# A change to a kernel

A Trainium2 kernel in raw Bass. Each change is traced through the code before it is run; then its result is given, and at the end why.

## The inputs

From the reference program:

~~~python
D_MODEL = 1024
BATCH = 1
SEQ = 512
DEPTH = 2
GRID_W = 64
CTX_LEN = 256
EPS = 1e-6
A_HEADS = 4
A_QK_DIM = 64
A_V_DIM = 2 * A_QK_DIM
B_HEADS = 8
B_HEAD_DIM = 64
A_Q_W = A_HEADS * 2 * A_QK_DIM
A_V_W = A_HEADS * A_V_DIM
B_W = B_HEADS * B_HEAD_DIM
ATTN_SPLITS = [A_Q_W, 2 * A_Q_W, 2 * A_Q_W + A_V_W, 2 * A_Q_W + A_V_W + B_W, 2 * A_Q_W + A_V_W + 2 * B_W]
ATTN_IN_W = 2 * A_Q_W + A_V_W + 3 * B_W
ATTN_OUT_W = A_V_W + B_W
Q_BLOCK = 128
NA_ROWS = 8
NA_COLS = 16
ROPE_BASE = 10000.0
CHUNK = 128
C_GROUPS = 8
C_WIDTH = D_MODEL
C_GROUP_W = C_WIDTH // C_GROUPS
PEER_HEADS = 8
N_KEYS = 128
N_EXPERTS = N_KEYS * N_KEYS
PEER_KEY_DIM = 256
PEER_HALF = PEER_KEY_DIM // 2
PEER_TOPK = 16
PEER_BLOCK = 128
N_ATTN_LAYERS = (DEPTH + 1) // 2
N_CHUNK_LAYERS = DEPTH // 2
kernel_name = "hybrid_diffattn_natten_chunkgmlp_peer_prefix"
_drawn_inputs = setup_inputs
def setup_inputs(seed: int = 0) -> dict:
    key = jax.random.key(seed)
    ks = jax.random.split(key, 26)
    D = D_MODEL
    La, Lc = N_ATTN_LAYERS, N_CHUNK_LAYERS
    def nrm(k, shape, s):
        return jax.random.normal(k, shape, jnp.float32) * s
    return {
        "x": nrm(ks[0], (BATCH, SEQ, D), 1.0),
        "c": nrm(ks[1], (BATCH, D), 1.0),
        "ctx": nrm(ks[2], (BATCH, CTX_LEN, D), 1.0),
        "c_ctx": nrm(ks[3], (D,), 1.0),
        "w_mod": nrm(ks[4], (DEPTH, D, 6 * D), D ** -0.5),
        "b_mod": nrm(ks[5], (DEPTH, 6 * D), 0.02),
        "attn_w_in": nrm(ks[6], (La, D, ATTN_IN_W), D ** -0.5),
        "attn_w_out": nrm(ks[7], (La, ATTN_OUT_W, D), ATTN_OUT_W ** -0.5),
        "lambda_q1": nrm(ks[8], (La, A_QK_DIM), 0.1),
        "lambda_k1": nrm(ks[9], (La, A_QK_DIM), 0.1),
        "lambda_q2": nrm(ks[10], (La, A_QK_DIM), 0.1),
        "lambda_k2": nrm(ks[11], (La, A_QK_DIM), 0.1),
        "subln_g": 1.0 + nrm(ks[12], (La, A_V_DIM), 0.05),
        "na_rpb": nrm(ks[13], (La, B_HEADS, 2 * NA_ROWS - 1, 2 * NA_COLS - 1), 0.5),
        "chunk_w_in": nrm(ks[14], (Lc, D, 2 * C_WIDTH), D ** -0.5),
        "chunk_b_in": nrm(ks[15], (Lc, 2 * C_WIDTH), 0.02),
        "chunk_ln_g": 1.0 + nrm(ks[16], (Lc, C_WIDTH), 0.05),
        "chunk_ln_b": nrm(ks[17], (Lc, C_WIDTH), 0.02),
        "chunk_w_s": nrm(ks[18], (Lc, C_GROUPS, CHUNK, CHUNK), CHUNK ** -0.5),
        "chunk_b_s": 1.0 + nrm(ks[19], (Lc, C_GROUPS, CHUNK), 0.05),
        "chunk_w_out": nrm(ks[20], (Lc, C_WIDTH, D), C_WIDTH ** -0.5),
        "peer_w_query": nrm(ks[21], (DEPTH, D, PEER_HEADS * PEER_KEY_DIM), D ** -0.5),
        "peer_sub_keys": nrm(ks[22], (DEPTH, PEER_HEADS, 2, N_KEYS, PEER_HALF), PEER_HALF ** -0.5),
        "peer_u": nrm(ks[23], (DEPTH, N_EXPERTS, D), D ** -0.5),
        "peer_v": nrm(ks[24], (DEPTH, N_EXPERTS, D), PEER_HEADS ** -0.5),
        "final_norm_g": 1.0 + nrm(ks[25], (D,), 0.05),
    }
def setup_inputs(seed=0):
    import zlib
    import numpy as np
    out = dict(_drawn_inputs(seed))
    spreads = {}
    factors = {'lambda_k1': 5.891, 'lambda_q2': 6.397, 'chunk_b_in': 3.39, 'chunk_ln_b': 4.607}
    for name, (base, spread) in spreads.items():
        noise = np.random.default_rng([zlib.crc32(name.encode()), seed]).standard_normal(out[name].shape)
        drawn = base * np.exp(spread * noise) if base else spread * noise
        out[name] = jnp.asarray(drawn.astype(out[name].dtype))
    for name, factor in factors.items():
        out[name] = (out[name] * factor).astype(out[name].dtype)
    return out
~~~

## The kernel

This version passes the check below. Parts that the changes do not touch are left out, as marked.

~~~python
import math
from contextlib import ExitStack
import numpy as np
import concourse.bass as bass
from concourse import mybir
F32 = mybir.dt.float32
F32R = mybir.dt.float32r
BF16 = mybir.dt.bfloat16
F16 = mybir.dt.float16
U32 = mybir.dt.uint32
ACT = mybir.ActivationFunctionType
ALU = mybir.AluOpType
AX = mybir.AxisListType.X
P = 128
D = 1024
KT = D // P
T = 512
TT = T // P
# ... lines 19 to 26 left out
QK_SCALE = DH ** -0.5
LAM_INIT = 0.8 - 0.6 * math.exp(-0.3 * 0)
EPS = 1e-6
PH, NKEY, TOPK = 8, 128, 16
HP = 2 * PH
NE = NKEY * NKEY
DEPTH = 2
NEG = -3.0e38
MASKED = -1.0e30
RING = 3
PARTS = 4
TOK = 8
NB = P // TOK
# ... lines 40 to 52 stand in the diff
NCAND = FULL * TOPK + (TOPK - FULL) * SHORT
BASE = 17408
# ... lines 55 to 58 left out
class Chain:
    def __init__(self, eng, sem, start=0):
        self.eng, self.sem, self.n = eng, sem, start
    def __call__(self, ins):
        self.n = self.n + 1
        ins.then_inc(self.sem, 1)
        self.eng.wait_ge(self.sem, self.n)
def backbone(nc, a, out):
    with ExitStack() as ctx:
        def sb(name, kib, shape, dt=F32):
            return nc.alloc_sbuf_tensor_at(name, shape, dt, offset=BASE + int(kib * 1024))
        def sem(name):
            return ctx.enter_context(nc.semaphore(name))
# ... lines 72 to 74 left out
        ident = sb("ident", 17.25, [P, P])
        iota = sb("iota", 17.75, [P, P])
# ... lines 77 to 151 left out
        Uhi = [sb(f"Uhi{n}", 96 + 4 * n, [P, KT, P], F32R) for n in range(3)]
        qhi_first = [[sb(f"qhi{layer}_{n}", at, [P, KT, P], F32R) for n, at in enumerate(places)]
# ... lines 154 to 159 stand in the diff
        ohi = sb("ohi", 56, [P, KT, T], F32R)
        olo = sb("olo", 24, [P, KT, T], F32R)
# ... lines 162 to 165 left out
        mixhi = [[sb(f"mixhi{part}_{n}", at, [P, CW], F32R) for n, at in enumerate(places)]
                 for part, places in enumerate(((72, 74, 104, 106), (120, 122, 124, 126)))]
        keysT = sb("keysT", 198, [P, HP, NKEY])
        S = sb("S", 108, [P, HP, TT, NKEY])
        eq = sb("eq", 140, [P, PH, TOPK, TOPK])
        cand = sb("cand", 140, [P, 2, PH, NCAND])
        hot_hi = sb("hot_hi", 140, [P, 2, P // 2, NHI], F16)
        hot_lo = sb("hot_lo", 143, [P, P // 2, TOPK], F16)
        hot_at = sb("hot_at", 145, [P, P // 2, NHI], F16)
        Ahot = [sb(f"Ahot{n}", at, [P, 2, TOK, P], F16) for n, at in enumerate((148, 156, 180))]
        Bhot = [sb(f"Bhot{n}", at, [P, TOK, P], F16) for n, at in enumerate((154, 162, 186))]
        wpart = sb("wpart", 136, [P, 2, P], F16)
        wleft = sb("wleft", 137, [P, P])
        pick2 = sb("pick2", 137.5, [P, P], F16)
        iotah = sb("iotah", 139, [P, P], F16)
        G_st = [sb("G_st0", 24, [P, NKEY, CHT]), sb("G_st1", 164, [P, NKEY, CHT])]
        topv = sb("topv", 180, [P, PH, 2, TOPK])
        topi = sb("topi", 181, [P, PH, 2, TOPK], U32)
        candv = sb("candv", 182, [P, PH, TOPK])
# ... lines 185 to 187 left out
        zsum = sb("zsum", 185, [P, 2, PH])
        key1 = sb("key1", 185.5, [P, PH, TOPK])
        key1u = sb("key1u", 186, [P, 3, PH, TOPK], U32)
        pick = [sb(f"pick{r}", 187.5 + 2 * r, [P, 4, PH, TOPK]) for r in range(TT)]
        pickT = [sb(f"pickT{r}", 198 + 2 * r, [P, 4, P]) for r in range(TT)]
# ... lines 193 to 203 stand in the diff
        def scores_of(u):
            b = 3 * (u % 2)
            return ps[:, b:b + 3, :].rearrange("p b n -> p (b n)").rearrange("p (m k) -> p m k", m=2)
        turned = ps[:, 6, :]
        o_bank = ps[:, 7, 0:P]
        osums = ps[:, 7, P:P + HA * TT]
        NIN, NOUT, NQ, NGI = 6, 2, 4, 4
# ... lines 211 to 216 left out
        W_GIN = W_Q0 + NQ
# ... lines 218 to 221 left out
        slot_of, landed_by, before = [], [], []
        taken = [[] for _ in range(RING + 1)]
        for n, (kind, layer, c) in enumerate(chunks):
# ... lines 225 to 232 left out
        IN_BANKS = 6
# ... lines 234 to 243 left out
        def columns(c, f, x, xl):
            lo = ring_lo[slot_of[W_IN + c]]
            cols = slice(f * P, (f + 1) * P)
# ... lines 247 to 250 left out
        def tokens(c, x, xl, tt):
            lo = ring_lo[slot_of[W_IN + c]]
            cols = slice(tt * P, (tt + 1) * P)
# ... lines 254 to 257 left out
        for c, (name, dst) in enumerate((("rope", qaT), ("rope", kaT), ("v", va), ("copy", qbT), ("copy", kbT),
                                         ("v", vb))):
            if name == "v":
                for tt in range(KK):
                    x, xl, at = (xinhi, xinlo, tt) if tt < TT else (xchi, xclo, tt - TT)
# ... lines 263 to 289 left out
        modall_in = [sem(f"modall_in{c}") for c in range(2 * D // CW)]
        w_in = [sem(f"w_in{n}") for n in range(RING + 1)]
# ... lines 292 to 346 left out
        pick_ready = sem("pick_ready")
        pickT_out = sem("pickT_out")
        bias_used = sem("bias_used")
        bank_shared = sem("bank_shared")
        H_step = sem("H_step")
        pickT_mm = sem("pickT_mm")
        hot_ready = sem("hot_ready")
        G_mm = sem("G_mm")
# ... lines 355 to 360 stand in the diff
        mix_split = sem("mix_split")
        mix_used = sem("mix_used")
# ... lines 363 to 379 left out
        up_mm = sem("up_mm")
        H_ready = sem("H_ready")
        dn_mm = sem("dn_mm")
# ... lines 383 to 451 left out
        def hot_bank(half):
            return ps[:, 2 + half % 4, :]
        def down_bank(d):
# ... lines 455 to 461 stand in the diff
            kind, layer, c = chunks[n]
            if kind == "attn_in":
                return proj_mm, sum(job[0] <= c for job in in_jobs)
            if kind == "attn_out":
# ... lines 466 to 473 left out
        def _(sp):
# ... lines 475 to 477 left out
            sp.dma_start(ident[:, :], a["ident"]).then_inc(consts_in, 16)
            def load_chunk(n):
                if before[n] is not None:
                    sp.wait_ge(*chunk_used(before[n]))
                kind, layer, c = chunks[n]
                sp.dma_start(slots[n][:, :, :],
                             a[kind][layer].rearrange("(k p) n -> p k n", p=P)[:, :, c * CW:(c + 1) * CW]
                             ).then_inc(w_in[slot_of[n]], 16)
# ... lines 486 to 531 left out
            def load_V(layer, m):
                if m >= 3:
                    sp.wait_ge(V_split, layer * NT + m - 2)
                elif m == 2:
                    sp.wait_ge(up_mm, (layer + 1) * NT - 4)
                else:
                    sp.wait_ge(pick_ready, (layer + 1) * TT)
                sp.dma_start(Vraw[m % 3][:, :], a["V"][layer, m // 2, m % 2]).then_inc(V_in[m % 3], 16)
            def load_act(layer, m):
                if m >= 4:
                    sp.wait_ge(H_ready, layer * NT + m - 3)
                elif m == 0:
                    sp.wait_ge(pick_ready, (layer + 1) * TT)
# ... lines 545 to 551 stand in the diff
                elif q == 1:
                    sp.wait_ge(up_mm, (layer + 1) * NT)
# ... lines 554 to 556 left out
            def peer_loads(layer):
                def load_U(pair):
                    if pair >= 3:
                        sp.wait_ge(up_mm, layer * NT + 2 * (pair - 2))
                    sp.dma_start(Uraw[pair % 3][:, :, :], a["UT"][layer, pair]).then_inc(U_in[pair % 3], 16)
                def store_gates(c):
                    sp.wait_ge(G_out, (layer * NCHT + c + 1) * (CHT // 4))
# ... lines 564 to 577 left out
                for n in range(2):
                    sp.wait_ge(G_stored[n], 16 * (layer + 1) * NCHT // 2)
# ... lines 580 to 584 left out
                for m in range(NT):
                    if m + 3 < NT:
                        load_V(layer, m + 3)
                    if m + 4 < NT:
# ... lines 589 to 597 stand in the diff
                        sp.dma_start(wsT[:, :, :], a["w_sT"]).then_inc(gl_in, 16)
                        sp.dma_start(bvrow[:, :], a["bv"]).then_inc(gl_in, 16)
# ... lines 600 to 611 left out
        def _(act_e):
# ... lines 613 to 647 left out
            def split_mix(i0, i1):
                for i in range(i0, i1):
# ... lines 650 to 654 left out
                    nc.scalar.copy(mixhi_of(i)[:, :], slots[n][:, mix_row(i), :]).then_inc(mix_hi, 1)
            def row_to_sbuf(n):
                act_e.wait_ge(row_mm, n + 1)
                nc.scalar.copy(modrow[:, n, :], ps[0:2, n, :]).then_inc(row_out, 1)
# ... lines 659 to 664 left out
            def split_in(i):
# ... lines 666 to 670 left out
                nc.scalar.copy(inhi[i % 4][:, :], slots[n][:, i % KT, :]).then_inc(in_hi, 1)
# ... lines 672 to 677 left out
            for i in range(NIN * KT):
                if i % KT == KT - 1:
                    for kind, c, done, dst, bank in in_evict:
                        if c == i // KT:
                            act_e.wait_ge(proj_mm, done)
                            nc.scalar.copy(dst, bank).then_inc(rope_raw if kind == "rope" else proj_out, 1)
# ... lines 684 to 689 left out
            def exps(u, m):
# ... lines 691 to 694 left out
                nc.scalar.activation(Ebuf[:, j % 4, :], scores_of(u)[:, m, :], ACT.Exp, bias=nmx[:, j:j + 1],
                                     scale=QK_SCALE, accum_out=zs[:, j:j + 1]).then_inc(exp_done, 1)
            def probsT_out(u, n):
# ... lines 698 to 701 left out
                nc.scalar.copy(ATbuf[u % 2][:, b0 * P:b1 * P], turned[:, 0:(b1 - b0) * P]).then_inc(probsT_ready, 1)
            def outputs(u):
                kind, h, qt = units[u]
                act_e.wait_ge(av_mm, u + 1)
                f = h if kind == "diff" else HA + h
                nc.scalar.copy(oT[:, f, qt * P:(qt + 1) * P], o_bank).then_inc(o_out, 1)
# ... lines 708 to 711 left out
            def split_rows(n):
                for k in K_ORDER[n:n + 1]:
# ... lines 714 to 717 left out
                    nc.scalar.copy(ohi[:, k, :], oT[:, k, :]).then_inc(o_hi, 1)
# ... lines 719 to 744 left out
            def split_query(layer, n):
                w = W_Q[layer] + n // 4
                slot, cols = query_tile(layer, n)
# ... lines 748 to 753 left out
                nc.scalar.copy(qhi_of(layer, n)[:, :, :], ring[slot][:, :, cols]).then_inc(U_hi, 1)
# ... lines 755 to 757 left out
            def peer_route(layer):
# ... lines 759 to 763 left out
                def split_U(m):
                    slot, cols = pair_of(m)
                    act_e.wait_ge(U_in[slot], 16 * sum(w % 3 == slot for w in range(m // 2 + 1))
                                  + 16 * layer * sum(w % 3 == slot for w in range(NG)))
                    if m >= 3:
                        act_e.wait_ge(up_mm, layer * NT + m - 2)
                    else:
                        act_e.wait_ge(q_mm, layer * HP + HP + m - 2)
                    nc.scalar.copy(Uhi[(HP + m) % 3][:, :, :], Uraw[slot][:, :, cols]).then_inc(U_hi, 1)
                queries(layer, NQ1, 6)
                for n in range(HP):
# ... lines 775 to 777 left out
                    nc.scalar.copy(qT[n % 2][:, :], query_bank(n)).then_inc(q_out, 1)
# ... lines 779 to 785 left out
                def gelu(m):
                    i = layer * NT + m
                    act_e.wait_ge(up_mm, i + 1)
                    at_least(act_e, act_stored[m % 2], 16 * (i // 2))
                    nc.scalar.activation(act_st[m % 2][:, :], up_bank(m), ACT.Gelu_apprx_tanh).then_inc(act_done, 1)
                def gates_out(b):
                    c = b * TOK // CHT
# ... lines 793 to 799 stand in the diff
                                             hot_bank(half).rearrange("p (t i) -> p t i", t=4), ACT.Copy,
                                             scale=1.0 / GSCALE).then_inc(G_out, 1)
                def store_act(m):
                    act_e.wait_ge(act_done, layer * NT + m + 1)
                    act_e.dma_start(act_dram[layer, m], act_st[m % 2][:, :]).then_inc(act_stored[m % 2], 16)
                for m in range(NT):
                    if 1 <= m < NT - 2:
                        split_U(m + 2)
                    gelu(m)
                    if m >= 1:
                        store_act(m - 1)
                    if m in EXP_AT:
                        r = EXP_AT[m]
                        act_e.wait_ge(gate_logits, layer * TT + r + 1)
                        nc.scalar.activation(pick[r][:, 3, :, :], pick[r][:, 3, :, :], ACT.Exp).then_inc(gate_exp, 1)
# ... lines 815 to 821 left out
            def split_V(layer, m):
                act_e.wait_ge(V_in[m % 3], 16 * sum(w % 3 == m % 3 for w in range(m + 1))
                              + 16 * layer * sum(w % 3 == m % 3 for w in range(NT)))
                if m >= 3:
# ... lines 826 to 833 stand in the diff
                    nc.scalar.activation(vsb[:, tt, c * CW:(c + 1) * CW], ps[:, c * TT + tt, :],
                                         ACT.Gelu_apprx_tanh).then_inc(v_gelu, 1)
# ... lines 836 to 856 left out
            for k in range(KT):
                act_e.wait_ge(y_ready, k + 1)
                nc.scalar.copy(yhi[:, k, :], yT[:, k, :]).then_inc(y_hi, 1)
# ... lines 860 to 865 left out
        def _(pe):
# ... lines 867 to 928 left out
            for i in range(NIN * KT):
# ... lines 930 to 935 left out
                for job_c, use, bank, operands, shared in in_jobs:
                    if job_c != c:
                        continue
                    if k == 0 and shared != 1 and use >= IN_BANKS:
                        kind, count = bank_user[use - IN_BANKS]
                        pe.wait_ge(rope_raw if kind == "rope" else proj_out, count)
# ... lines 942 to 958 left out
            pe.wait_ge(proj_out, sum(e[0] == "copy" for e in in_evict))
            pe.wait_ge(rope_out, 2 * HA)
            def scores(u):
                kind, h, qt = units[u]
# ... lines 963 to 981 left out
            def av(u):
                kind, h, qt = units[u]
# ... lines 984 to 1042 left out
            def weights_still(hi, lo):
                def tile(g, k, j):
                    cols = slice(j * P, j * P + P)
# ... lines 1046 to 1058 left out
            def peer_route(layer):
# ... lines 1060 to 1067 left out
                def query(n, k):
                    slot, cols = query_tile(layer, n)
# ... lines 1070 to 1074 left out
                pe.wait_ge(U_split, layer * (HP + REST_AT) + NQ1)
# ... lines 1076 to 1082 left out
                for n in range(NQ1, HP):
                    i = layer * HP + n
                    pe.wait_ge(U_split, layer * (HP + REST_AT) + n + 1)
# ... lines 1086 to 1089 left out
                    mm.then_inc(q_mm, 1)
                    for late in {3: (0, 1), 4: (2, 3)}.get(n, (n - 1,)):
# ... lines 1092 to 1099 stand in the diff
                                                 pick[r][:, n, :, :].rearrange("p h k -> p (h k)"), ident[:, :])
                    mm.then_inc(pickT_mm, 1)
                def up(m):
                    i = layer * NT + m
                    if m < REST_AT:
                        pe.wait_ge(U_split, layer * (HP + REST_AT) + HP + m + 1)
                    else:
                        pe.wait_ge(U_rest, layer * (NT - REST_AT) + m - REST_AT + 1)
                    at_least(pe, act_done, i - 1)
                    slot, cols = pair_of(m)
                    for k in range(KT):
                        hi, lo = Uhi[(HP + m) % 3][:, k, :], Ulo[slot][:, k, cols]
                        for j, (w, x) in enumerate(((hi, xhi), (hi, xlo), (lo, xhi))):
                            mm = nc.tensor.matmul(up_bank(m), w, x[:, k, :],
# ... lines 1114 to 1120 stand in the diff
                        at_least(pe, G_out, half - 3)
                        for t in range(4 * i, 4 * i + 4):
                            for w in range(2):
                                mm = nc.tensor.matmul(hot_bank(half)[:, t % 4 * P:(t % 4 + 1) * P],
                                                      Bhot[b % 3][:, t, :], Ahot[b % 3][:, w, t, :],
                                                      start=(w == 0), stop=(w == 1))
                        mm.then_inc(G_mm, 1)
                for m in range(NT):
                    up(m)
                    if m in TURN_AT:
                        turn_picks(TURN_AT[m])
# ... lines 1132 to 1139 stand in the diff
                    pe.wait_ge(H_ready, i + 1)
                    for d in range(KT):
                        if m == 0 and d == 6:
# ... lines 1143 to 1151 stand in the diff
                    if m < NT - 1:
                        mm.then_inc(dn_mm, 1)
# ... lines 1154 to 1189 left out
        def _(pool):
# ... lines 1191 to 1196 left out
            def peer_rests(layer):
                for n in range(HP):
                    pool.wait_ge(U_hi, layer * NW + n + 1)
                    slot, cols = query_tile(layer, n)
# ... lines 1201 to 1203 left out
                for m in range(REST_AT):
                    pool.wait_ge(U_hi, layer * NW + HP + m + 1)
                    slot, cols = pair_of(m)
# ... lines 1207 to 1214 stand in the diff
                nc.gpsimd.tensor_tensor(ylo[:, k, :], yT[:, k, :], yhi[:, k, :].bitcast(F32),
# ... lines 1216 to 1221 stand in the diff
            def modulation(layer, n0, n1, who):
                first = layer == 0 and n1 <= g1
# ... lines 1224 to 1238 left out
            def stats(n):
                width, inv = NORMS[n][1], RINV[n]
                dve.wait_ge(sq_used, (n + 1) * KT)
                if n >= 2:
                    nc.vector.tensor_scalar(roots[:, 0, :], ps[:, NORM_BANK[n], 0:TT], EPS, 1.0 / (D * D),
                                            ALU.add, ALU.mult).then_inc(ms_ready, 1)
# ... lines 1245 to 1262 left out
            def scaled(n):
# ... lines 1264 to 1271 left out
                for k in range(KT):
                    scale = fing[:, k:k + 1] if sc is None else mods[:, layer, sc + k, who:who + 1]
                    nc.vector.scalar_tensor_tensor(out=dst[:, k, :], in0=src[:, k, :], scalar=scale,
                                                   in1=inv, op0=ALU.mult, op1=ALU.mult).then_inc(x_scaled, 1)
# ... lines 1276 to 1279 left out
            def sum_part(m):
# ... lines 1281 to 1287 left out
                for k in range(rows):
                    w, c = modw[mslot[m]][:, k, :], condS[:, part * rows + k, 0:1]
                    if part == 0 and k == 0:
                        ins = nc.vector.tensor_scalar(macc[:, i % 2, :], w, c, None, ALU.mult)
                    else:
                        ins = nc.vector.scalar_tensor_tensor(out=macc[:, i % 2, :], in0=w, scalar=c,
# ... lines 1294 to 1296 left out
                ins.then_inc(mod_read, 1)
# ... lines 1298 to 1322 left out
            for i in range(NIN * KT):
# ... lines 1324 to 1331 left out
                if i - 1 in ROPE_AT:
# ... lines 1333 to 1336 left out
                    nc.vector.tensor_tensor(ropes[rope], ropes[rope], ropetmp[:, :], ALU.add).then_inc(rope_out, 1)
# ... lines 1338 to 1344 left out
            def maxima(u):
                kind, h, qt = units[u]
# ... lines 1347 to 1356 left out
                else:
                    step(nc.vector.tensor_reduce(mxc[:, u % 2, :], scores_of(u)[:, :, T:TK], AX, ALU.max))
                    row = NA_ROWS - 1 - 2 * qt
                    for m in range(2):
                        near = scores_of(u)[:, m, 0:T]
                        last = nc.vector.tensor_tensor_reduce(
                            out=near, in0=near,
                            in1=btab[h % 2][:, m, row:row + NA_ROWS, :].rearrange("p r c -> p (r c)"),
                            scale=1.0, scalar=mxc[:, u % 2, m:m + 1], op0=ALU.add, op1=ALU.max,
                            accum_out=mx[:, j + m:j + m + 1])
# ... lines 1367 to 1369 left out
                nc.vector.tensor_scalar(nmx[:, j:j + 2], mx[:, j:j + 2], -QK_SCALE, None,
                                        ALU.mult).then_inc(nmax_ready, 1)
            def probabilities(u):
                kind, h, qt = units[u]
# ... lines 1374 to 1397 left out
            def normed(h):
                dve.wait_ge(spread_mm, h + 1)
                nc.vector.scalar_tensor_tensor(out=oT[:, h, :], in0=oT[:, h, :], scalar=subg8[:, :],
                                               in1=ps[:, 7, :], op0=ALU.mult, op1=ALU.mult).then_inc(o_normed, 1)
# ... lines 1402 to 1427 left out
            def add_projection(layer):
                for f in range(KT):
                    dve.wait_ge(h_mm, layer * KT + f + 1)
                    nc.vector.scalar_tensor_tensor(out=hT[:, f, :], in0=ps[:, f, :],
                                                   scalar=mods[:, layer, g1 + f, 0:1], in1=hT[:, f, :],
                                                   op0=ALU.mult, op1=ALU.add).then_inc(h_added, 1)
# ... lines 1434 to 1436 left out
            def peer_route(layer):
                def picks(r):
                    chosen = pick[r]
# ... lines 1440 to 1486 left out
                    for half, keys in enumerate((key1[:, :, :], chosen[:, 2, :, :])):
                        step(nc.vector.tensor_tensor(eq[:, :, :, :],
                                                     iota16[:, :].unsqueeze(1).unsqueeze(1).to_broadcast(shape),
                                                     rank[:, half, :, :].unsqueeze(3).to_broadcast(shape),
                                                     ALU.is_equal))
                        step(nc.vector.tensor_tensor(eq[:, :, :, :], eq[:, :, :, :],
                                                     topi[:, :, half, :].unsqueeze(2).to_broadcast(shape), ALU.mult))
                        step(nc.vector.tensor_reduce(keys, eq[:, :, :, :], AX, ALU.add))
# ... lines 1495 to 1500 stand in the diff
                                                 ALU.bitwise_and))
                    nc.vector.tensor_copy(chosen[:, 0:2, :, :], key1u[:, 1:3, :, :])
                def weights(r):
                    chosen = pick[r]
                    dve.wait_ge(gate_exp, layer * TT + r + 1)
                    step(nc.vector.tensor_reduce(zsum[:, 0, :], chosen[:, 3, :, :], AX, ALU.add))
                    step(nc.vector.reciprocal(zsum[:, 1, :], zsum[:, 0, :]))
                    nc.vector.tensor_tensor(chosen[:, 3, :, :], chosen[:, 3, :, :],
# ... lines 1509 to 1515 stand in the diff
                def rest_of_U(m):
                    slot, cols = pair_of(m)
                    dve.wait_ge(U_hi, layer * NW + HP + m + 1)
# ... lines 1519 to 1528 stand in the diff
                    step(nc.vector.tensor_copy(wpart[:, 0, :], wleft[:, :]))
                    step(nc.vector.tensor_tensor(wpart[:, 1, :], wleft[:, :], wpart[:, 0, :], ALU.subtract))
                    for half in range(2):
                        cols = slice(half * P // 2, (half + 1) * P // 2)
                        at_least(dve, hot_ready, tile * NB + half * NB // 2)
# ... lines 1534 to 1541 left out
                        for w in range(2):
                            last = nc.vector.tensor_tensor(hot_hi[:, w, :, :], hot_at[:, :, :],
                                                           wpart[:, w, cols].unsqueeze(2).to_broadcast(shape),
                                                           ALU.mult)
# ... lines 1546 to 1553 stand in the diff
                            shape = [P, TOK, P]
                            nc.vector.tensor_tensor(
                                Bhot[b % 3][:, :, :], iotah[:, :].unsqueeze(1).to_broadcast(shape),
                                pick2[:, half * (P // 2) + t0:half * (P // 2) + t0 + TOK
                                      ].unsqueeze(2).to_broadcast(shape), ALU.is_equal)
                            shape = [P, TOK, NHI, TOPK]
                            for w in range(2):
                                last = nc.vector.tensor_tensor(
                                    Ahot[b % 3][:, w, :, :].rearrange("p t (a b) -> p t a b", b=TOPK),
                                    hot_hi[:, w, t0:t0 + TOK, :].unsqueeze(3).to_broadcast(shape),
# ... lines 1564 to 1584 stand in the diff
                    dve.wait_ge(V_hi, layer * NT + m + 1)
                    nc.vector.tensor_tensor(Vlo[m % 3][:, :], Vraw[m % 3][:, :], Vhi[m % 3][:, :].bitcast(F32),
                                            ALU.subtract).then_inc(V_split, 1)
# ... lines 1588 to 1608 stand in the diff
                                                   scalar=mods[:, layer, g2 + d, 0:1], in1=hT[:, d, :],
                                                   op0=ALU.mult, op1=ALU.add).then_inc(dn_added, 1)
# ... lines 1611 to 1624 left out
            nc.vector.tensor_scalar(rstd[:, 0, :], bnag[:, :, 1], EPS, None, ALU.add).then_inc(var_ready, 1)
            dve.wait_ge(std_ready, 1)
            step(nc.vector.reciprocal(rstd[:, 1, :], rstd[:, 0, :]))
            for tt in range(TT):
# ... lines 1629 to 1631 left out
                nc.vector.tensor_tensor(row, row, lnb[:, :], ALU.add).then_inc(v_normed, 1)
            dve.wait_ge(u_gelu, KT)
            for g in range(KT):
# ... lines 1635 to 1639 left out
                nc.vector.tensor_tensor(yT[:, g, :], svb[:, g % 2, :], uT[:, g, :], ALU.mult).then_inc(y_ready, 1)
# ... lines 1641 to 1646 left out
def constants():
# ... lines 1648 to 1650 left out
    axis, half, i = d // 32, d % 32 // 16, d % 16
# ... lines 1652 to 1661 left out
    return {
        "ones": np.full((P, P), 1.0 / D, f), "ident": np.eye(P, dtype=f),
        "iota": np.tile(np.arange(P, dtype=f), (P, 1)), "iota16": np.tile(np.arange(TOPK, dtype=f), (P, 1)),
# ... lines 1665 to 1710 left out
~~~

## The check

Each version is built for the chip and then run in the instruction-level simulator with its race detector on. The run must end, and the outputs must be finite and agree with the reference within bounds. A version can fail by a data race, a semaphore race, a deadlock, NaN or inf, wrong values, a read of memory that it has not written, or a refusal by the build. The simulator fills memory that was never written with NaN and refuses most reads of bytes that still belong to an earlier tile.

## Change 1, to the kernel above

~~~diff
--- before.py
+++ after.py
@@ -40,13 +40,18 @@
 NT = NE // P
 NG = NKEY // 2
 CHT = 32
-NCHT = T // CHT
+TD = T - P
+RD = TT - 1
+NCHT = TD // CHT
 NGRP = 4
 HOTS_AT = 56
 REST_AT = HOTS_AT + 1
 EXP_AT = {13: 0, 25: 1, 37: 2, 49: 3}
-TURN_AT = {28: 0, 40: 1, 51: 2, 53: 3}
+TURN_AT = {40: 1, 51: 2, 53: 3}
 LEAD = 112
+NPK = PH * TOPK
+SUM_AT = 8
+NVROW = 4
 NHI = NKEY // TOPK
 GSCALE = float(2 ** 15)
 FULL, SHORT = 4, 4
@@ -154,6 +159,12 @@
                      for layer, places in enumerate(((112, 116, 96), (112, 116, 104)))]
         qhi_ring = [sb(f"qhi{n}", at, [P, KT, P], F32R) for n, at in enumerate((96, 100, 104, 28, 32, 36))]
         rdiag = sb("rdiag", 108, [P, TT, P])
+        vrow = [sb(f"vrow{n}", at, [P, D]) for n, at in enumerate((60, 64, 68, 104))]
+        acc = sb("acc", 74, [P, D])
+        eidx = sb("eidx", 187.5, [P, NPK], U32)
+        aidx = sb("aidx", 188, [P, NPK], U32)
+        picked = sb("picked", 188.5, [P, PH, TOPK])
+        row_no = sb("row_no", 19.5, [P, 1])
         act_st = [sb("act_st0", 196, [P, T]), sb("act_st1", 20, [P, T])]
         qT = [sb(f"qT{n}", 24 + 2 * n, [P, T]) for n in range(2)]
         ring_lo = [sb(f"ring_lo{n}", 134 + 16 * n, [P, KT, CW], F32R) for n in range(RING + 1)]
@@ -193,11 +204,11 @@
         Vraw = [sb(f"Vraw{n}", at, [P, D]) for n, at in enumerate((108, 112, 84))]
         Vhi = [sb(f"Vhi{n}", at, [P, D], F32R) for n, at in enumerate((116, 120, 88))]
         Vlo = [sb(f"Vlo{n}", at, [P, D], F32R) for n, at in enumerate((124, 128, 92))]
-        act = [sb(f"act{n}", at, [P, T]) for n, at in enumerate((132, 80, 82, 72))]
+        act = [sb(f"act{n}", at, [P, TD]) for n, at in enumerate((132, 80, 82, 72))]
         Gin = [sb(f"Gin{n}", at, [P, NCHT, NGRP, CHT]) for n, at in enumerate((198, 96))]
-        Hf = [sb(f"Hf{n}", 24 + 2 * n, [P, T]) for n in range(2)]
-        Hhi = [sb(f"Hhi{n}", 28 + 2 * n, [P, T], F32R) for n in range(3)]
-        Hlo = [sb(f"Hlo{n}", 34 + 2 * n, [P, T], F32R) for n in range(3)]
+        Hf = [sb(f"Hf{n}", 24 + 2 * n, [P, TD]) for n in range(2)]
+        Hhi = [sb(f"Hhi{n}", 28 + 2 * n, [P, TD], F32R) for n in range(3)]
+        Hlo = [sb(f"Hlo{n}", 34 + 2 * n, [P, TD], F32R) for n in range(3)]
         G_dram = nc.dram_tensor("G_scratch", (DEPTH, NCHT, P, NKEY, CHT), F32, kind="Internal").ap()
         act_dram = nc.dram_tensor("act_scratch", (DEPTH, NT, P, T), F32, kind="Internal").ap()
         ps = ctx.enter_context(nc.psum_tensor("ps", [P, 8, T], F32))
@@ -355,6 +366,11 @@
         G_out = sem("G_out")
         G_stored = [sem(f"G_stored{n}") for n in range(2)]
         act_done = sem("act_done")
+        idx_ready = sem("idx_ready")
+        picked_in = [sem(f"picked_in{h}") for h in range(PH)]
+        vrow_in = [sem(f"vrow_in{n}") for n in range(NVROW)]
+        acc_done = sem("acc_done")
+        H_hi = sem("H_hi")
         act_stored = [sem(f"act_stored{n}") for n in range(2)]
         act_in = [sem(f"act_in{n}") for n in range(4)]
         mix_hi = sem("mix_hi")
@@ -455,7 +471,9 @@
             return ps[:, (d + 2) % KT, :]
         def batches_after(m):
             b = m - HOTS_AT
-            return [b] if 0 <= b < TT * NB else []
+            return [b] if 0 <= b < RD * NB else []
+        def sums_until(m):
+            return 0 if m < SUM_AT else min(NPK, ((m - SUM_AT + 1) * NPK + NT - SUM_AT - 4) // (NT - SUM_AT - 3))
         n_mixer = [KT, 2 * KT]
         n_peer = [KT, 2 * KT]
         def chunk_used(n):
@@ -545,7 +563,7 @@
                 else:
                     sp.wait_ge(up_mm, (layer + 1) * NT - (0 if m == 3 else 4))
                 sp.wait_ge(act_stored[m % 2], 16 * (layer * NT // 2 + m // 2 + 1))
-                sp.dma_start(act[m % 4][:, :], act_dram[layer, m]).then_inc(act_in[m % 4], 16)
+                sp.dma_start(act[m % 4][:, :], act_dram[layer, m][:, P:T]).then_inc(act_in[m % 4], 16)
             def load_gates(layer, q):
                 if q >= 2:
                     sp.wait_ge(H_ready, layer * NT + (q - 1) * NGRP)
@@ -589,9 +607,9 @@
                         load_act(layer, m + 4)
                     if m % NGRP == NGRP - 1 and m // NGRP + 2 < NT // NGRP:
                         load_gates(layer, m // NGRP + 2)
-                    if layer == 0 and 16 <= m < 16 + RING:
-                        load_chunk(W_GIN + m - 16)
-                    if layer == 0 and m == 24:
+                    if layer == 0 and 64 <= m < 64 + RING:
+                        load_chunk(W_GIN + m - 64)
+                    if layer == 0 and m == 72:
                         for dst, name in ((lng, "ln_g"), (lnb, "ln_b"), (bsb, "b_s")):
                             sp.dma_start(dst[tuple(slice(None) for _ in dst.shape)],
                                          a[name].partition_broadcast(P)).then_inc(gl_in, 16)
@@ -793,7 +811,7 @@
                     if b * TOK % CHT == 0:
                         at_least(act_e, G_stored[c % 2], 16 * (layer * NCHT // 2 + c // 2))
                     for i in range(2):
-                        half = (layer * TT * NB + b) * 2 + i
+                        half = (layer * RD * NB + b) * 2 + i
                         act_e.wait_ge(G_mm, half + 1)
                         t0 = b * TOK % CHT + 4 * i
                         nc.scalar.activation(G_st[c % 2][:, :, t0:t0 + 4].rearrange("p i t -> p t i"),
@@ -826,8 +844,14 @@
                     act_e.wait_ge(dn_mm, layer * (NT - 1) + m - 2)
                 nc.scalar.copy(Vhi[m % 3][:, :], Vraw[m % 3][:, :]).then_inc(V_hi, 1)
             def peer_dense(layer):
-                for m in range(2, NT):
-                    split_V(layer, m)
+                for m in range(NT):
+                    i = layer * NT + m
+                    act_e.wait_ge(H_step, i + 1)
+                    if m >= 3:
+                        act_e.wait_ge(dn_mm, layer * (NT - 1) + m - 2)
+                    nc.scalar.copy(Hhi[m % 3][:, :], Hf[m % 2][:, :]).then_inc(H_hi, 1)
+                    if m + 2 < NT:
+                        split_V(layer, m + 2)
             def v_out(c):
                 for tt in range(TT):
                     act_e.wait_ge(v_mm, c * TT + tt + 1)
@@ -1092,8 +1116,8 @@
                         key_scores(late)
                 key_scores(HP - 1)
                 def turn_picks(r):
-                    tile = r + layer * TT
-                    pe.wait_ge(pick_ready, tile + 1)
+                    tile = r - 1 + layer * RD
+                    pe.wait_ge(pick_ready, layer * TT + r + 1)
                     at_least(pe, pickT_out, tile - 1)
                     for n in range(4):
                         mm = nc.tensor.transpose(ps[:, 6 + r % 2, n * P:(n + 1) * P],
@@ -1114,7 +1138,7 @@
                                                   start=(k == 0 and j == 0), stop=(k == KT - 1 and j == 2))
                     mm.then_inc(up_mm, 1)
                 def gate_weights(b):
-                    n = layer * TT * NB + b
+                    n = layer * RD * NB + b
                     pe.wait_ge(hot_ready, n + 1)
                     for i in range(2):
                         half = n * 2 + i
@@ -1132,8 +1156,8 @@
                     for b in batches_after(m):
                         gate_weights(b)
             def peer_dense(layer):
-                pe.wait_ge(G_out, (layer + 1) * T // 4)
-                pe.wait_ge(pickT_out, (layer + 1) * TT)
+                pe.wait_ge(G_out, (layer + 1) * TD // 4)
+                pe.wait_ge(pickT_out, (layer + 1) * RD)
                 for m in range(NT):
                     i = layer * NT + m
                     pe.wait_ge(V_split, i + 1)
@@ -1143,9 +1167,12 @@
                             pe.wait_ge(act_done, (layer + 1) * NT)
                         cols = slice(d * P, (d + 1) * P)
                         for j, (w, x) in enumerate(((Vhi, Hhi), (Vhi, Hlo), (Vlo, Hhi))):
-                            mm = nc.tensor.matmul(down_bank(d), w[m % 3][:, cols], x[m % 3][:, :],
+                            mm = nc.tensor.matmul(down_bank(d)[:, P:T], w[m % 3][:, cols], x[m % 3][:, :],
                                                   start=(m == 0 and j == 0), stop=(m == NT - 1 and j == 2))
                         if m == NT - 1:
+                            if d == 0:
+                                pe.wait_ge(acc_done, (layer + 1) * NPK)
+                            mm = nc.tensor.transpose(down_bank(d)[:, 0:P], acc[:, cols], ident[:, :])
                             mm.then_inc(dn_last, 1)
                             if d >= 3:
                                 square_sums(2 * layer + 3, d - 3)
@@ -1207,8 +1234,31 @@
                     nc.gpsimd.tensor_tensor(Ulo[slot][:, :, cols], Uraw[slot][:, :, cols],
                                             Uhi[(HP + m) % 3][:, :, :].bitcast(F32),
                                             ALU.subtract).then_inc(U_split, 1)
+            def peer_rows(layer):
+                def gather_act(p):
+                    nc.gpsimd.indirect_dma_start(
+                        picked[:, :, :].rearrange("p h k -> p (h k)")[:, p:p + 1], None,
+                        act_dram.rearrange("l m p (t o) -> (l m p t) o", o=1),
+                        bass.IndirectOffsetOnAxis(ap=aidx[:, p:p + 1], axis=0)).then_inc(picked_in[p // TOPK], 16)
+                def gather_V(p):
+                    if p >= NVROW:
+                        pool.wait_ge(acc_done, layer * NPK + p - NVROW + 1)
+                    nc.gpsimd.indirect_dma_start(
+                        vrow[p % NVROW][:, :], None, a["V"].rearrange("l g h p d -> (l g h p) d"),
+                        bass.IndirectOffsetOnAxis(ap=eidx[:, p:p + 1], axis=0)).then_inc(vrow_in[p % NVROW], 16)
+                pool.wait_ge(idx_ready, layer + 1)
+                pool.wait_ge(up_mm, (layer + 1) * NT)
+                for n in range(2):
+                    pool.wait_ge(act_stored[n], 16 * (layer + 1) * NT // 2)
+                for p in range(TOPK):
+                    gather_act(p)
+                for p in range(NPK):
+                    gather_V(p)
+                    if p + TOPK < NPK:
+                        gather_act(p + TOPK)
             mix_rest(0, 2 * KT)
             peer_rests(0)
+            peer_rows(0)
             mix_rest(2 * KT, 6 * KT + 4)
             for k in range(KT):
                 pool.wait_ge(y_hi, k + 1)
@@ -1216,6 +1266,7 @@
                                         ALU.subtract).then_inc(y_split, 1)
             mix_rest(6 * KT + 4, 8 * KT)
             peer_rests(1)
+            peer_rows(1)
         @block.vector
         def _(dve):
             step = Chain(dve, dve_step)
@@ -1495,6 +1546,14 @@
                     nc.vector.tensor_tensor(chosen[:, 3, :, :], candv[:, :, :],
                                             candv[:, :, 0:1].to_broadcast([P, PH, TOPK]), ALU.subtract
                                             ).then_inc(gate_logits, 1)
+                    if r == 0:
+                        step(nc.vector.scalar_tensor_tensor(out=key1[:, :, :], in0=key1[:, :, :], scalar=float(NKEY),
+                                                            in1=chosen[:, 2, :, :], op0=ALU.mult, op1=ALU.add))
+                        step(nc.vector.tensor_scalar(key1[:, :, :], key1[:, :, :], float(layer * NE), None, ALU.add))
+                        step(nc.vector.tensor_copy(eidx[:, :].rearrange("p (h k) -> p h k", h=PH), key1[:, :, :]))
+                        nc.vector.tensor_scalar(aidx[:, :].rearrange("p (h k) -> p h k", h=PH), key1[:, :, :],
+                                                float(T), row_no[:, 0:1], ALU.mult, ALU.add).then_inc(idx_ready, 1)
+                        return
                     step(nc.vector.tensor_copy(key1u[:, 0, :, :], key1[:, :, :]))
                     nc.vector.tensor_scalar(key1u[:, 1, :, :], key1u[:, 0, :, :], NKEY - TOPK, None, ALU.bitwise_and)
                     step(nc.vector.tensor_scalar(key1u[:, 2, :, :], key1u[:, 0, :, :], TOPK - 1, None,
@@ -1509,7 +1568,7 @@
                                             zsum[:, 1, :].unsqueeze(2).to_broadcast([P, PH, TOPK]), ALU.mult
                                             ).then_inc(pick_ready, 1)
                 def turned(r):
-                    tile = layer * TT + r
+                    tile = layer * RD + r - 1
                     dve.wait_ge(pickT_mm, tile + 1)
                     nc.vector.tensor_copy(pickT[r][:, :, :].rearrange("p n t -> p (n t)"), ps[:, 6 + r % 2, :]
                                           ).then_inc(pickT_out, 1)
@@ -1519,10 +1578,10 @@
                     nc.vector.tensor_tensor(Ulo[slot][:, :, cols], Uraw[slot][:, :, cols],
                                             Uhi[(HP + m) % 3][:, :, :].bitcast(F32), ALU.subtract).then_inc(U_rest, 1)
                 def one_hots(r):
-                    tile = layer * TT + r
+                    tile = layer * RD + r - 1
                     dve.wait_ge(pickT_out, tile + 1)
                     at_least(dve, hot_ready, tile * NB)
-                    if r == 0:
+                    if r == 1:
                         step(nc.vector.tensor_copy(iotah[:, :], iota[:, :]))
                     step(nc.vector.tensor_copy(pick2[:, :], pickT[r][:, 2, :]))
                     step(nc.vector.tensor_scalar(wleft[:, :], pickT[r][:, 3, :], GSCALE, None, ALU.mult))
@@ -1546,8 +1605,8 @@
                         step(last)
                         carry_wait()
                         for q in range(NB // 2):
-                            b = r * NB + half * (NB // 2) + q
-                            n = layer * TT * NB + b
+                            b = (r - 1) * NB + half * (NB // 2) + q
+                            n = layer * RD * NB + b
                             rest_of_U(REST_AT + b)
                             at_least(dve, G_mm, n * 2 - 4)
                             t0 = q * TOK
@@ -1564,21 +1623,24 @@
                                     hot_lo[:, t0:t0 + TOK, :].unsqueeze(2).to_broadcast(shape), ALU.mult)
                             last.then_inc(hot_ready, 1)
                 dve.wait_ge(S_ready, (layer + 1) * HP)
+                if layer == 0:
+                    step(nc.vector.tensor_tensor_reduce(
+                        out=eq[:, 0, 0:PH, :].rearrange("p j k -> p (j k)"), in0=ident[:, :],
+                        in1=iota[:, :], scale=1.0, scalar=0.0, op0=ALU.mult, op1=ALU.add, accum_out=row_no[:, :]))
                 picks(0)
                 picks(1)
                 weights(0)
                 picks(2)
                 weights(1)
-                turned(0)
                 picks(3)
                 weights(2)
                 turned(1)
                 weights(3)
                 turned(2)
                 turned(3)
-                for r in range(TT):
+                for r in range(1, TT):
                     one_hots(r)
-                for m in range(REST_AT + TT * NB, NT):
+                for m in range(REST_AT + RD * NB, NT):
                     rest_of_U(m)
             def peer_dense(layer):
                 def rest_of_V(m):
@@ -1588,21 +1650,40 @@
                 def gated(m):
                     i = layer * NT + m
                     q = m // NGRP
+                    if m >= 2:
+                        dve.wait_ge(H_hi, i - 1)
                     dve.wait_ge(act_in[m % 4], 16 * (layer * NT // 4 + m // 4 + 1))
                     dve.wait_ge(G_in[q % 2], 16 * (layer * NT // NGRP // 2 + q // 2 + 1))
-                    if m >= 3:
-                        dve.wait_ge(dn_mm, layer * (NT - 1) + m - 2)
                     nc.vector.tensor_tensor(Hf[m % 2][:, :].rearrange("p (c t) -> p c t", t=CHT),
                                             act[m % 4][:, :].rearrange("p (c t) -> p c t", t=CHT),
                                             Gin[q % 2][:, :, m % NGRP, :], ALU.mult).then_inc(H_step, 1)
-                    dve.wait_ge(H_step, i * 2 + 1)
-                    nc.vector.tensor_copy(Hhi[m % 3][:, :], Hf[m % 2][:, :]).then_inc(H_step, 1)
-                    dve.wait_ge(H_step, i * 2 + 2)
+                def rest_of_H(m):
+                    i = layer * NT + m
+                    dve.wait_ge(H_hi, i + 1)
+                    if m >= 3:
+                        dve.wait_ge(dn_mm, layer * (NT - 1) + m - 2)
                     nc.vector.tensor_tensor(Hlo[m % 3][:, :], Hf[m % 2][:, :], Hhi[m % 3][:, :].bitcast(F32),
                                             ALU.subtract).then_inc(H_ready, 1)
+                def add_row(p):
+                    h, k = p // TOPK, p % TOPK
+                    if k == 0:
+                        dve.wait_ge(picked_in[h], 16 * TOPK * (layer + 1))
+                        step(nc.vector.tensor_tensor(picked[:, h, :], picked[:, h, :], pick[0][:, 3, h, :], ALU.mult))
+                    dve.wait_ge(vrow_in[p % NVROW], 16 * (layer * NPK // NVROW + p // NVROW + 1))
+                    if p == 0:
+                        ins = nc.vector.tensor_scalar(acc[:, :], vrow[0][:, :], picked[:, 0, 0:1], None, ALU.mult)
+                    else:
+                        dve.wait_ge(acc_done, layer * NPK + p)
+                        ins = nc.vector.scalar_tensor_tensor(out=acc[:, :], in0=vrow[p % NVROW][:, :],
+                                                             scalar=picked[:, h, k:k + 1], in1=acc[:, :],
+                                                             op0=ALU.mult, op1=ALU.add)
+                    ins.then_inc(acc_done, 1)
                 for m in range(NT):
+                    gated(m)
                     rest_of_V(m)
-                    gated(m)
+                    rest_of_H(m)
+                    for p in range(sums_until(m - 1), sums_until(m)):
+                        add_row(p)
                 for d in range(KT):
                     dve.wait_ge(dn_last, layer * KT + d + 1)
                     nc.vector.scalar_tensor_tensor(out=hT[:, d, :], in0=down_bank(d),
~~~

### Trace

1. Hunks in order.
   - Constants: `TD = 384`, `RD = 3`, `NCHT = 12`; `TURN_AT` loses tile 0; `NPK = 128`, `SUM_AT`, `NVROW = 4`.
   - New tensors: `vrow` at 60, 64, 68, 104; `acc` at 74; `eidx` at 187.5; `aidx` at 188; `picked` at 188.5; `row_no` at 19.5.
   - `act`, `Hf`, `Hhi`, `Hlo` shrink to 384 columns.
   - New semaphores: `idx_ready`, `picked_in`, `vrow_in`, `acc_done`, `H_hi`.
   - `batches_after` drops to 48 batches; `sums_until` is new; `act` loads read columns `P:T`; chunk loads move from m=16 to m=64.
   - ACT: the `half` count uses RD; `peer_dense` now makes `Hhi`.
   - PE: tile counts use RD; down matmuls write `[:, P:T]`; `acc` is transposed into `[:, 0:P]`.
   - Pool: `peer_rows` gathers.
   - DVE: index arithmetic and an early return for r=0, `row_no`, one-hots for tiles 1 to 3, `gated` split in two, `add_row`.

2. Batch counts. Layer 0 runs n=0..47, layer 1 runs n=48..95. `Bhot[b % 3]` with `at_least(dve, G_mm, n * 2 - 4)`: the previous user is n-3, whose second half brings G_mm to 2(n-2) = 2n-4. Since 48 % 3 = 0, this also holds at the layer boundary. `G_out` gains 96 per layer, and PE waits for `(layer + 1) * 384 // 4 = 96`. With `NCHT = 12` the two `G_stored` semaphores take six stores each, matching `16 * (layer + 1) * 12 // 2`. These counts agree.

3. Could the route deadlock without `turned(0)`? DVE reaches `turned(1)` after `weights(2)`, which needs ACT's exp at m=37. PE turns tile 1 at m=40. `weights(3)` needs m=49, tile 2 is turned at 51, and tile 3 at 53 with `pick_ready` 4. Batch b needs `rest_of_U(57 + b)` first, and PE consumes the batch after up(56+b). The remaining U rests run from 57+48 = 105. Nothing circular appears. In layer 1 tile 3 reuses bank 7 with only `pickT_out >= 2`, yet `pe.wait_ge(pickT_out, (layer + 1) * RD)` in layer 0 already demanded 3.

4. Index values. `key1*128 + key2 + layer*16384` matches row `(l g h p)` of V. `aidx = that*512 + row_no`; the largest is 32767*512 + 127 = 16776831, below 2^24, so fp32 VectorE arithmetic keeps it exact, as the Trainium skill's VectorE page requires. `row_no` is the row sum of ident*iota, hence the partition number, which is the token in tile 0. The arithmetic is right when written.

5. Do the index bytes survive until the gather? `pick[0]` is `[P, 4, 8, 16]` F32, 2 KiB at 187.5..189.5. Thus `eidx` (187.5..188) lies on field 0, `aidx` (188..188.5) on field 1, `picked` (188.5..189) on field 2, and the weights stay in field 3. For r=0 the early `return` skips the writes of fields 0 and 1, and field 2 was read into `key1` before any gather. Against `pick[0]` the placement is sound.

6. Other tensors around 187.5 must be checked too. `Bhot` is `[P, TOK, P]` F16 at `(154, 162, 186)`. Per partition that is 8 * 128 * 2 = 2048 bytes, so `Bhot[2]` covers 186..188. Its last 512 bytes, tokens 6 and 7 of the batch, are exactly 187.5..188, which is `eidx`. Formerly field 0 of `pick[0]` was dead by then because `turned(0)` had copied it out. Is `eidx` dead too?

7. Order of writes and reads. `eidx` is written in `picks(0)`. `one_hots` then writes `Bhot[b % 3]` for b=2, 5, ..., 47, and 47 % 3 = 2. Pool's `peer_rows` waits for `idx_ready` and then `pool.wait_ge(up_mm, (layer + 1) * NT)`. PE's up(104) onwards comes after `gate_weights(47)` at m=103, which waited for `hot_ready` 48. So every gather reads `eidx` after all sixteen writes of `Bhot[2]`. No printed line rewrites `eidx` in between. The clobbering is ordered by semaphores, so it is not a race on this path; it happens on every schedule.

8. What `gather_V` then reads. Each partition of `Bhot[2]` holds, for tokens 6 and 7 of batch 47, `iotah == pick2`: one fp16 1.0 (0x3C00) among 128 halves, the rest 0. Seen as U32, each 64-word half of `eidx` has one nonzero word: 0x3C00 = 15360 if the key is even, 0x3C000000 = 1006632960 if odd. V has 2*16384 = 32768 rows. Across 128 partitions and two tokens, odd keys are practically certain, so an index far past V is used. The call passes no bound. The remaining indices are 0 or 15360, so even clamped results would sum wrong rows.

9. `aidx` begins at 188, just past `Bhot[2]`. `Ahot[2]` is 2*8*128*2 = 4096 bytes at 180..184 and clear. `picked` and field 3 are also past 188. Only `eidx` is hit.

10. `vrow[3]` at 104..108 is the old `Uhi[2]`; the `up_mm` wait closes it. `Gin[1]` is now 6 KiB, 96..102, clear of it. `act[3]` ends at 73.5, below `acc` at 74. Slot reuse: `gather_V(p)` waits for `acc_done >= p - 3`, meaning row p-4 was consumed. `vrow_in` per slot has one DMA in flight. `picked_in[h]` waits for all 16 gathers, the full count.

11. H pipeline. `gated(m)` waits for `H_hi >= m-1`, the copy of m-2. Does `rest_of_H(m-2)` read `Hf[m % 2]` before that overwrite? Yes: it is earlier on DVE than `gated(m-1)`, whose `H_step` ACT's copy m-1 waits for, and `rest_of_H(m-1)` waits for that copy's `H_hi` before `gated(m)`. `Hhi` and `Hlo` wait for `dn_mm` m-2. ACT's copy m needs only `H_step`, so no cycle arises.

12. PSUM. The last matmul of bank d is followed by the transpose into columns 0..127; accumulation is finished, so clearing bits harms nothing, and PE writes land in order. `sums_until(124)` = (117*128+116)//117 = 128, so PE's wait for `acc_done` can be met.

13. The ring addresses behind the moved `load_chunk` and the waits of `split_mix` are left out, so nothing is concluded there.

14. The counts and waits hold, but `eidx` shares 512 bytes with `Bhot[2]`, which is rewritten before the first gather. Certain on every schedule, the V gather takes fp16 one-hot bits as row numbers, reading another tile's data and then reaching far outside V. The forecast is an out-of-bounds or foreign-data read in layer 0; finite wrong values would follow only if such indices were tolerated.

Verdict before the run: it reads memory that it has not written, or goes out of bounds (chance of passing: 3 in 100).

### Result

The version read memory that it had not written, or went out of bounds.

~~~text
RuntimeError: Attempt to read data for sbuf tensor eidx_166 (id: 123) accessed memory that's potentially conflicting with
  - Bhot2_204 (line 74, 
~~~

## Trying a fix

Steps 6 to 8 found it: `eidx_166` at 187.5 shares bytes with `Bhot2_204`, rewritten before Pool's gather; the message is cut after `line 74`. `eidx` needs bytes unused until that read. Exchanging it with `picked`, first written after `Bhot[2]`'s last read, adds no space.

~~~diff
--- before.py
+++ after.py
@@ -162,7 +162,7 @@
         vrow = [sb(f"vrow{n}", at, [P, D]) for n, at in enumerate((60, 64, 68, 104))]
         acc = sb("acc", 74, [P, D])
-        eidx = sb("eidx", 187.5, [P, NPK], U32)
+        eidx = sb("eidx", 188.5, [P, NPK], U32)
         aidx = sb("aidx", 188, [P, NPK], U32)
-        picked = sb("picked", 188.5, [P, PH, TOPK])
+        picked = sb("picked", 187.5, [P, PH, TOPK])
         row_no = sb("row_no", 19.5, [P, 1])
         act_st = [sb("act_st0", 196, [P, T]), sb("act_st1", 20, [P, T])]
~~~

`eidx` at 188.5 replaces field 2 of `pick[0]` after its read into `key1`. `picked` at 187.5 is written after Pool's `up_mm` wait, which follows the last `Bhot[2]` matmul. Layer 1 overwrites either only after DVE has waited for the gathers. Space is unchanged. The risks are left-out users of `row_no`, `acc` and `vrow` bytes, and an unexercised second fault in the gathers or `mixhi` reuse; a pass is more likely than not. Chance of passing: 73 in 100.

The patched version read memory that it had not written, or went out of bounds.

~~~text
RuntimeError: Attempt to read data for sbuf tensor ones_row_68 (id: 25) accessed memory that's potentially conflicting with
  - row_no_169 (line 74, 
~~~

### A second try, on top of the first

The first fault is gone, and one that it did not cause now shows. The message, cut after `line 74`, says that a read of `ones_row_68` meets bytes last written through `row_no_169`. The change placed `row_no` at 19.5; the declaration of `ones_row` is left out, but it must cover that word. The `tensor_tensor_reduce` in layer 0 stores partition numbers there, and a later, likely broadcasting, read of `ones_row` would take them as ones. `row_no` needs a word dead until `aidx` is computed. `zsum` at 185 is such a place: only `weights` writes it, after `picks(0)`, on the same engine. `weights` then destroys the numbers, so layer 1 must compute them again; `ident` and `iota` still serve there, for the transposes and `iotah`.

~~~diff
--- before.py
+++ after.py
@@ -165,5 +165,5 @@
         aidx = sb("aidx", 188, [P, NPK], U32)
         picked = sb("picked", 187.5, [P, PH, TOPK])
-        row_no = sb("row_no", 19.5, [P, 1])
+        row_no = sb("row_no", 185, [P, 1])
         act_st = [sb("act_st0", 196, [P, T]), sb("act_st1", 20, [P, T])]
         qT = [sb(f"qT{n}", 24 + 2 * n, [P, T]) for n in range(2)]
@@ -1624,8 +1624,7 @@
                             last.then_inc(hot_ready, 1)
                 dve.wait_ge(S_ready, (layer + 1) * HP)
-                if layer == 0:
-                    step(nc.vector.tensor_tensor_reduce(
-                        out=eq[:, 0, 0:PH, :].rearrange("p j k -> p (j k)"), in0=ident[:, :],
-                        in1=iota[:, :], scale=1.0, scalar=0.0, op0=ALU.mult, op1=ALU.add, accum_out=row_no[:, :]))
+                step(nc.vector.tensor_tensor_reduce(
+                    out=eq[:, 0, 0:PH, :].rearrange("p j k -> p (j k)"), in0=ident[:, :],
+                    in1=iota[:, :], scale=1.0, scalar=0.0, op0=ALU.mult, op1=ALU.add, accum_out=row_no[:, :]))
                 picks(0)
                 picks(1)
~~~

`row_no` now lives only from its reduction to the `aidx` line, inside bytes that `weights(0)` overwrites afterwards, so `ones_row` keeps its values. Layer 1 recomputes it after the `S_ready` wait, when the `zsum` of layer 0 has been read. The reduction also writes `eq` in layer 1, which `picks` does anyway. The left-out tensors before `zsum` could reach past 185 only by overlapping it already. Later users of `acc` and `vrow` bytes remain the main risk. Chance of passing: 77 in 100.

The patched version passed the check.

The pass, with both patches applied, confirms that `eidx` and `row_no` now keep their values until their last reads in the simulator; the patched version was not run on a chip. It cures both faults; the only wait it adds is the one that `step` puts on DVE after the reduction in layer 1. It gives up one thing: the `row_no` reduction runs in each layer instead of once. That only `weights` writes `zsum` holds for the printed lines and rests otherwise on left-out ones.

## Why change 1 failed

One rule of the check decides the case, and both messages apply it: most reads through one tensor of bytes last written through another are refused, so a new value's bytes must stay free of other writes until its last read, and no older value that is still to be read may lie there.

In the passing kernel `Bhot[2]` overwrote those bytes of `pick[0]` as well, but `turn_picks(0)` and `turned(0)` had already carried them through PSUM to `pickT[0]`. The change dropped that copy and kept data in the bytes. The word that `row_no` took was not dead: the tensor is new, and by the second message the bytes there were still to be read through `ones_row`.

A chip would be harmed by the first fault too: by the code, the V gather would use one-hot bit patterns as row numbers. That was not run.

The trace in hindsight. Steps 6 and 7 decided the first fault: the overlap, then the order that puts every `Bhot[2]` write before the gather. The first run stopped at the read of `eidx`, so the far index derived in step 8 was not reached.

No step checked `row_no` at 19.5. Step 4 vouched for its values only, and "Only `eidx` is hit" in step 9 holds for the tensors around 187.5, not for the whole change. The fault there showed only after the first patch.

One remark in step 11 is false: ACT's copy m does not need only `H_step`, since from m = 3 on it also waits for `dn_mm` m-2, and the `split_V(m + 1)` ahead of it on ACT waits for `dn_mm` m-1 from m = 2 to m = 126. Those matmuls need only H and V tiles of earlier m and work that comes before `peer_dense`, so there is still no cycle.

Step 10 left open whether `vrow` at 60, 64 and 68 and `acc` at 74 meet live tensors in left-out lines. The patched version keeps those places, and its pass supports them in the simulator. Step 13 rested on left-out lines and said so; the pass supports the moved `load_chunk` as well.

To carry over. When a change keeps data in bytes that used to be dead after a copy such as `turned(0)`, add up in bytes every tensor placed over them and check each write between the new data's write and its last read. Do the same for each new tensor, even one as small as `row_no`, and look also for older values that are read after it is written.
